# A change to a kernel

A Trainium2 kernel in Tile for eight cores. Each change is traced through the code before it is run; then its result is given, and at the end why.

## The inputs

From the reference program:

~~~python
D_MODEL = 1024
BATCH = 1
SEQ = 256
DEPTH = 2
GRID_W = 64
CTX_LEN = 256
D_A = 1024
CONV_W = 3
B_HEADS = 16
B_HEAD = 64
D_B = B_HEADS * B_HEAD
R_W = 64
R_A = 64
R_G = 128
GN_EPS = 64e-5
C_HEADS = 16
C_KV = 4
C_GROUP = C_HEADS // C_KV
HEAD_DIM = 64
WINDOW = 128
ATT_BLOCK = 128
ATT_SCALE = HEAD_DIM ** -0.5
ROPE_THETA = 10000.0
NEG_INF = -1e30
D_FF = 2816
NORM_EPS = 1e-6
N_BRANCH = 3
IN_SPLITS = (D_A, D_A, D_A, 3 * D_B, 2 * R_W, 2 * R_A, R_G,
             C_HEADS * HEAD_DIM, C_KV * HEAD_DIM, C_KV * HEAD_DIM, N_BRANCH * D_MODEL)
N_IN = sum(IN_SPLITS)
kernel_name = "hybrid_conv_rwkv7_swa_diffusion_trunk"
_drawn_inputs = setup_float32
def setup_float32(seed: int = 0) -> dict:
    key = jax.random.key(0)
    ks = iter(jax.random.split(key, 40))
    f = jnp.float32
    L = DEPTH
    def nrm(shape, scale):
        return jax.random.normal(next(ks), shape, f) * scale
    def gain(shape):
        return 1.0 + nrm(shape, 0.05)
    return {
        'x': nrm((BATCH, SEQ, D_MODEL), 1.0),
        'c': nrm((BATCH, D_MODEL), 1.0),
        'ctx': nrm((BATCH, CTX_LEN, D_MODEL), 1.0),
        'c_ctx': nrm((D_MODEL,), 1.0),
        'ada_w': nrm((L, D_MODEL, 6 * D_MODEL), 0.5 * D_MODEL ** -0.5),
        'ada_b': nrm((L, 6 * D_MODEL), 0.02),
        'norm1_g': gain((L, D_MODEL)),
        'w_in': nrm((L, D_MODEL, N_IN), D_MODEL ** -0.5),
        'conv_a_w': nrm((L, CONV_W, D_A), CONV_W ** -0.5),
        'a_out_w': nrm((L, D_A, D_MODEL), D_A ** -0.5),
        'rwkv_mu': jax.random.uniform(next(ks), (L, 2, 3 * D_B), f, 0.0, 0.4),
        'rwkv_w0': jax.random.uniform(next(ks), (L, 2, D_B), f, -6.0, -1.0),
        'rwkv_w2': nrm((L, 2, R_W, D_B), 0.5 * R_W ** -0.5),
        'rwkv_a0': nrm((L, 2, D_B), 0.1),
        'rwkv_a2': nrm((L, 2, R_A, D_B), R_A ** -0.5),
        'rwkv_g2': nrm((L, R_G, D_B), R_G ** -0.5),
        'rwkv_k_k': 0.85 + nrm((L, D_B), 0.05),
        'rwkv_k_a': gain((L, D_B)),
        'rwkv_r_k': nrm((L, B_HEADS, B_HEAD), 0.1),
        'rwkv_ln_g': gain((L, D_B)),
        'rwkv_ln_b': nrm((L, D_B), 0.02),
        'rwkv_out_w': nrm((L, D_B, D_MODEL), D_B ** -0.5),
        'attn_sink': nrm((L, C_HEADS), 0.5),
        'attn_out_w': nrm((L, C_HEADS * HEAD_DIM, D_MODEL), (C_HEADS * HEAD_DIM) ** -0.5),
        'w_o': nrm((L, D_MODEL, D_MODEL), D_MODEL ** -0.5),
        'norm2_g': gain((L, D_MODEL)),
        'ffn_up': nrm((L, D_MODEL, 2 * D_FF), D_MODEL ** -0.5),
        'ffn_conv': nrm((L, CONV_W, 2 * D_FF), CONV_W ** -0.5),
        'ffn_down': nrm((L, D_FF, D_MODEL), D_FF ** -0.5),
        'final_norm_g': gain((D_MODEL,)),
    }
def setup_float32(seed=0):
    import zlib
    import numpy as np
    out = dict(_drawn_inputs(seed))
    spreads = {}
    factors = {'rwkv_w2': 8.0,
     'rwkv_a0': 8.0,
     'rwkv_k_k': 4.118,
     'rwkv_k_a': 4.099,
     'rwkv_ln_g': 8.0,
     'rwkv_ln_b': 8.0,
     'attn_sink': 64.0,
     'norm2_g': 2.758}
    for name, (base, spread) in spreads.items():
        noise = np.random.default_rng([zlib.crc32(name.encode()), seed]).standard_normal(out[name].shape)
        drawn = base * np.exp(spread * noise) if base else spread * noise
        out[name] = __import__('jax').numpy.asarray(drawn.astype(out[name].dtype))
    for name, factor in factors.items():
        out[name] = (out[name] * factor).astype(out[name].dtype)
    return out
def setup_inputs():
    return {k: jnp.asarray(v).astype(jnp.bfloat16) for k, v in setup_float32(0).items()}
~~~

## The kernel

This version passes the check below. Parts that the changes do not touch are left out, as marked.

~~~python
import numpy as np
import ml_dtypes
import concourse.bass as bass
from concourse import mybir
from concourse.kernels.custom_comms.mesh import tile_mesh_allgather_device, tile_mesh_alltoall_device
A = mybir.AluOpType
F = mybir.ActivationFunctionType
BF = mybir.dt.bfloat16
F32 = mybir.dt.float32
C8 = ("core_a", "core_b", "hbm")
RG = [list(range(8))]
KAP = float(np.exp(-0.5) * 0.5)
NT = 256
NPR = 58
LEVELS = (2, 4, 8, 16, 32, 64)
def input_shard_spec():
    last3 = (None, None, C8)
    return {
        "conv_a_w": last3, "a_out_w": last3, "rwkv_out_w": last3, "attn_out_w": last3,
        "rwkv_w0": last3, "rwkv_a0": last3,
        "rwkv_w2": (None, None, None, C8), "rwkv_a2": (None, None, None, C8), "rwkv_g2": last3,
        "rwkv_k_k": (None, C8), "rwkv_k_a": (None, C8), "rwkv_r_k": (None, C8, None),
        "rwkv_ln_g": (None, C8), "rwkv_ln_b": (None, C8),
        "attn_sink": (None, C8), "ffn_down": (None, C8, None),
    }
# ... lines 26 to 32 left out
    def add(name, a):
        nonlocal n
        a = np.asarray(a, dtype=np.float32).reshape(128, -1)
        cols[name] = (n, a.shape[1])
        parts.append(a)
        n += a.shape[1]
# ... lines 39 to 95 left out
def kernel(tc, ins, outs):
    nc = tc.nc
    V, S, G, T = nc.vector, nc.scalar, nc.gpsimd, nc.tensor
    packed, ccols, rope_np = _consts()
    out = outs[0]
    from contextlib import ExitStack
    with ExitStack() as es:
        P = es.enter_context(tc.sbuf_pool(name="persist", bufs=1))
        W = es.enter_context(tc.sbuf_pool(name="work", bufs=2))
        PS = es.enter_context(tc.psum_pool(name="psum", bufs=1))
        body = _Body(tc, nc, ins, out, P, W, PS, packed, ccols, rope_np)
        body.run()
def _seq(*gens):
    for g in gens:
        if g is not None:
            yield from g
def _weave(*gens):
    live = []
    for g in gens:
        live.append(list(g) if isinstance(g, tuple) else [g, 1, 0])
    while live:
        for e in list(live):
            if e[2] > 0:
                e[2] -= 1
                continue
            for _ in range(e[1]):
                try:
                    next(e[0])
                except StopIteration:
                    live.remove(e)
                    break
        yield
def _drain(g):
    for _ in g:
        pass
class _Body:
    def __init__(self, tc, nc, ins, out, P, W, PS, packed, ccols, rope_np):
        self.tc, self.nc, self.ins, self.out = tc, nc, ins, out
        self.P, self.W, self.PS = P, W, PS
        self.packed, self.ccols, self.rope_np = packed, ccols, rope_np
        self.evn = 0
        self.uid = 0
    def pt(self, shape, dt=BF, name="p"):
        self.uid += 1
        return self.P.tile(list(shape), dt, name=f"{name}{self.uid}", tag=f"{name}{self.uid}")
    def wt(self, shape, tag, dt=BF, bufs=2):
        self.uid += 1
        return self.W.tile(list(shape), dt, name=f"{tag}_{self.uid}", tag=tag, bufs=bufs)
    def ps(self, shape, tag="mm", dt=F32):
        self.uid += 1
        bufs = {"mm": 3, "rk": 5}[tag]
        return self.PS.tile(list(shape), dt, name=f"ps_{tag}_{self.uid}", tag=tag, bufs=bufs)
    def c(self, name):
        o, n = self.ccols[name]
        return self.cst[:, o:o + n]
    def evac(self, o, i, scale=None):
        nc = self.nc
        self.evn ^= 1
        if self.evn:
            if scale is None:
                nc.scalar.activation(o, i, F.Copy)
            else:
                nc.scalar.activation(o, i, F.Copy, scale=scale)
        else:
            if scale is None:
                nc.vector.tensor_copy(o, i)
            else:
                nc.vector.tensor_scalar(out=o, in0=i, scalar1=scale, scalar2=None, op0=A.mult)
    def mmk(self, o, pairs):
        n = len(pairs)
        for i, (l, r) in enumerate(pairs):
            self.nc.tensor.matmul(o, l, r, start=(i == 0), stop=(i == n - 1))
    def setup(self):
        nc, ins = self.nc, self.ins
        sy, sc, G = nc.sync, nc.scalar, nc.gpsimd
        V, S, T = nc.vector, nc.scalar, nc.tensor
        pid = sy.partition_id()
# ... lines 173 to 176 left out
        ne = self.packed[0].shape[1]
        self.cst = self.pt([128, ne + self.packed[1].shape[1]], BF, "cst")
        self.rope = self.pt([128, 512], F32, "rope")
        rA = self.pt([44, 128], BF, "rowsA")
        rows = self.pt([96, 128], BF, "rowsB")
        V.memset(rows[:], 0.0)
        def prow(eng, r0, src, t=None):
            t = rows if t is None else t
            eng.dma_start(out=t[r0:r0 + src.shape[0], 0:src.shape[-1]], in_=src)
        xt, xo = {}, {}
        for s in "cl":
# ... lines 188 to 196 left out
        prow(sc, 16, ins["norm1_g"].rearrange("l (r q) -> (l r) q", q=128), rA)
        sc.dma_start(out=self.cst[:, 0:ne], in_=ce_d[:])
        sc.dma_start(out=xt["c"][:], in_=ins["ctx"][0].rearrange("(t p) c -> p t c", p=128))
        prow(G, 18, ins["rwkv_w0"].rearrange("l d q -> (l d) q"))
# ... lines 201 to 209 left out
        with self.tc.manual_schedule(engines={mybir.EngineType.SP}):
# ... lines 211 to 219 left out
            for i, w in enumerate((128, 128, 96)):
                prow(sy, 52 + 12 * i, ins["ffn_conv"].rearrange("l t (h q) -> (l t h) q", q=2816)[:, bass.ds(pid * 352 + i * 128, w)])
            self.load_w(0, 0)
            sy.dma_start(out=self.cst[:, ne:], in_=cst_d[:])
            sy.dma_start(out=self.rope[:], in_=rope_d[:])
            self.load_w(0, 1)
            self.load_ada(0, (2, 3, 4, 5))
            self.load_w(0, 2)
            self.load_w(0, 3)
        self.rows = rows
        self.rA = rA
        self.diag = {}
    def silu_c(self):
        nc = self.nc
        V, S, T, G = nc.vector, nc.scalar, nc.tensor, nc.gpsimd
        rA = self.rA
        ident = self.c("ident")
        cps = self.ps([128, 44], "rk", BF)
        T.transpose(cps[:], rA[:], ident[0:44, 0:44])
        cth = self.pt([128, 16], F32, "cth")
        S.activation(cth[:], cps[:, 0:16], F.Tanh, scale=0.5)
        ch2 = self.pt([128, 16], F32, "ch2")
        V.tensor_scalar(out=ch2[:], in0=cps[:, 0:16], scalar1=0.5, scalar2=None, op0=A.mult)
        self.sc = self.pt([128, 2, 8], BF, "scb")
        V.scalar_tensor_tensor(out=self.sc[:].rearrange("p v k -> p (v k)"), in0=cth[:], scalar=1.0, in1=ch2[:], op0=A.add, op1=A.mult)
# ... lines 245 to 253 left out
    def params(self):
        nc = self.nc
        V, T = nc.vector, nc.tensor
        pps = self.ps([128, 96], "rk", BF)
        T.transpose(pps[:], self.rows[:], self.c("ident")[0:96, 0:96])
        pt = self.PT
        V.tensor_copy(pt[:], pps[:])
        V.tensor_scalar(out=self.dvA[:], in0=pt[:, 18:26], scalar1=0.5, scalar2=None, op0=A.mult)
        V.tensor_scalar(out=self.dvK[:, 0, :], in0=pt[:, 28:30], scalar1=0.5, scalar2=None, op0=A.mult)
        V.tensor_scalar(out=self.dvK[:, 1, :], in0=pt[:, 28:30], scalar1=-0.5, scalar2=1.0, op0=A.mult, op1=A.add)
        V.tensor_scalar(out=self.dvG[:], in0=pt[:, 30:36], scalar1=0.5, scalar2=None, op0=A.mult)
        m = pt[:, 6:18].rearrange("p (l j e) -> p l j e", l=2, j=2)
        V.tensor_tensor(out=self.dvM[:], in0=m[:, :, 0, :], in1=m[:, :, 1, :], op=A.add)
        V.tensor_scalar(out=self.dvM[:], in0=self.dvM[:], scalar1=-1.0, scalar2=1.0, op0=A.mult, op1=A.add)
    def col(self, name, l, j=0):
        pt = self.PT
        i = {"w0": lambda: self.dvA[:, 2 * l + j:2 * l + j + 1], "a0": lambda: self.dvA[:, 4 + 2 * l + j:5 + 2 * l + j],
             "ka": lambda: self.dvK[:, 0, l:l + 1], "ka1": lambda: self.dvK[:, 1, l:l + 1],
             "rk": lambda: self.dvG[:, l:l + 1], "lng": lambda: self.dvG[:, 2 + l:3 + l], "lnb": lambda: self.dvG[:, 4 + l:5 + l],
             "kk": lambda: pt[:, 26 + l:27 + l],
             "n0": lambda: self.PA[:, 8 * l:8 + 8 * l], "n1": lambda: pt[:, 36 + 8 * l:44 + 8 * l],
             "adab": lambda: self.PA[:, 16 + 6 * l:22 + 6 * l], "fng": lambda: pt[:, 88:96],
             "conv": lambda: pt[:, 3 * l + j:3 * l + j + 1]}[name]
        return i()
    def load_ada(self, l, ms):
        wa = self.ins["ada_w"][l].rearrange("(k p) c -> p k c", p=128)
        for m in ms:
            if m % 2 == 0:
                self._ada_t = self.wt([128, 2, 8, 128], "gx", BF, 6)
            t = self._ada_t[:, m % 2]
            self.nc.sync.dma_start(out=t, in_=wa[:, :, bass.ds(self.pid * 128 + 1024 * m, 128)])
            self.ada[l][m] = t
    def load_w(self, l, part):
        nc, ins = self.nc, self.ins
        sy = nc.sync
        pid = self.pid
        kvh = pid // 2
        w = self.w[l]
        wi = ins["w_in"][l].rearrange("(k p) c -> p k c", p=128)
        def ld(nm, src, n, tag=None):
            w[nm] = self.wt([128, 8, n], tag or f"w{nm}", BF, 1)
            sy.dma_start(out=w[nm][:], in_=src)
        if part == 0:
            ld("lora", wi[:, :, 6144:6528], 384)
            big = self.wt([128, 3, 8, 128], "wrkv", BF, 1)
            self.wgate = big
            for j, nm in ((1, "k"), (0, "r"), (2, "v")):
                w[nm] = big[:, j]
                sy.dma_start(out=w[nm], in_=wi[:, :, bass.ds(pid * 128 + (3072 + 1024 * j), 128)])
            for nm, key in (("w2", "rwkv_w2"), ("a2", "rwkv_a2")):
                w[nm] = self.wt([128, 128], f"w{nm}", BF, 1)
                sy.dma_start(out=w[nm][:], in_=ins[key][l].rearrange("d r c -> (d r) c"))
        if part == 1:
            w["g2"] = self.wt([128, 128], "wg2", BF, 1)
            sy.dma_start(out=w["g2"][:], in_=ins["rwkv_g2"][l])
            kv = w["kv"] = self.wt([128, 8, 128], "wkv", BF, 1)
            sy.dma_start(out=kv[:, :, 0:64], in_=wi[:, :, bass.ds(kvh * 64 + 7552, 64)])
            sy.dma_start(out=kv[:, :, 64:128], in_=wi[:, :, bass.ds(kvh * 64 + 7808, 64)])
            ld("q", wi[:, :, bass.ds(pid * 128 + 6528, 128)], 128)
            w["sink"] = self.pt([128, 2], F32, f"sink{l}_")
            nc.gpsimd.dma_start(out=w["sink"][:], in_=ins["attn_sink"][l:l + 1, :].broadcast_to([128, 2]))
            big2 = self.wt([128, 3, 8, 128], "wA", BF, 1)
            for j, nm in enumerate(("cb", "cc", "cx")):
                w[nm] = big2[:, j]
                sy.dma_start(out=w[nm], in_=wi[:, :, bass.ds(pid * 128 + 1024 * j, 128)])
            big3 = self.wt([128, 3, 8, 128], "wB", BF, 1)
            for j, nm in enumerate(("ga", "gb", "gc")):
                w[nm] = big3[:, j]
                sy.dma_start(out=w[nm], in_=wi[:, :, bass.ds(pid * 128 + (8064 + 1024 * j), 128)])
        if part == 2:
            for nm, key in (("oa", "a_out_w"), ("oc", "attn_out_w"), ("ob", "rwkv_out_w")):
                ld(nm, ins[key][l].rearrange("(k p) c -> p k c", p=128), 128)
            w["wo"] = self.wt([128, 8, 1024], "wwo", BF, 1)
            sy.dma_start(out=w["wo"][:], in_=ins["w_o"][l].rearrange("(k p) c -> p k c", p=128))
        if part == 3:
            fu = ins["ffn_up"][l].rearrange("(k p) c -> p k c", p=128)
            ld("fv", fu[:, :, bass.ds(pid * 352 + 2816, 352)], 352)
            ld("fg", fu[:, :, bass.ds(pid * 352, 352)], 352, "wB")
            w["fd"] = self.wt([128, 3, 1024], "wA", BF, 1)
            fd = ins["ffn_down"][l]
            sy.dma_start(out=w["fd"][:, 0:2, :], in_=fd[0:256].rearrange("(k p) c -> p k c", p=128))
            sy.dma_start(out=w["fd"][0:96, 2, :], in_=fd[256:352])
    def build_diags(self, l, names, eng):
        ident = self.c("ident")
        pt = self.PT
        def mk(nm, cols_ap, n):
            t = self.wt([128, n, 128], f"dg{nm}", BF, 1)
            for j in range(n):
                eng.tensor_scalar(out=t[:, j, :], in0=ident, scalar1=cols_ap(j), scalar2=None, op0=A.mult)
            self.diag[(l, nm)] = t
        def mucol(j):
            sec, tap = j // 3, j % 3
            if tap == 1:
                return self.dvM[:, l, sec:sec + 1]
            i = 6 + l * 6 + (3 if tap == 2 else 0) + sec
            return pt[:, i:i + 1]
        def ffncol(j):
            half, i, tap = j // 9, (j % 9) // 3, j % 3
            o = 52 + 12 * i + l * 6 + tap * 2 + half
            return pt[:, o:o + 1]
        for nm in names:
            if nm == "mu":
                mk("mu", mucol, 9)
            elif nm == "conv":
                mk("conv", lambda j: self.col("conv", l, j), 3)
            else:
                mk("ffn", ffncol, 18)
    def ada_stage(self, l, ms, split=False):
        nc = self.nc
        T, V = nc.tensor, nc.vector
        n = len(ms)
        m0 = ms[0]
        ap = self.ps([128, 2 * n], "rk")
        for i, m in enumerate(ms):
            for k in range(8):
                T.matmul(ap[:, 2 * i:2 * i + 2], self.ada[l][m][:, k, :], self.sc[:, :, k], start=(k == 0), stop=(k == 7))
        mine = self.pt([128, n, 2], F32, f"mmine{l}{m0}_")
        V.tensor_tensor(out=mine[:], in0=ap[:].rearrange("p (m v) -> p m v", v=2),
                        in1=self.col("adab", l)[:, m0:m0 + n].unsqueeze(2).to_broadcast([128, n, 2]), op=A.add)
        mods = self.pt([128, 8, n, 2], F32, f"mods{l}{m0}_")
        tile_mesh_allgather_device(self.tc, mods[:], mine[:], "R p m v -> S p R m v", replica_groups=RG)
        self._ada = (l, ms, mods)
        if not split:
            self.ada_recv()
    def ada_recv(self):
        V = self.nc.vector
        l, ms, mods = self._ada
        if not hasattr(self, "mod"):
            self.mod = {(a, b): {} for a in range(2) for b in "cl"}
        for v, s in ((0, "l"), (1, "c")):
            d = self.mod[(l, s)]
            for i, m in enumerate(ms):
                j = m // 3
                if l == 1 and s == "c" and j == 1:
# ... lines 388 to 394 left out
                else:
                    if j == 0:
                        gh = self.pt([128, 8], F32, f"gh{l}{s}_")
                        V.tensor_scalar(out=gh[:], in0=mods[:, :, i, v], scalar1=0.5, scalar2=None, op0=A.mult)
                        d["g0"] = gh[:]
                    else:
                        d["g1"] = mods[:, :, i, v]
    def rsq(self, x, n, mul, eps, dt=BF, pn=128):
        V = self.nc.vector
        v = self.wt([pn, n], f"rqv{n}", F32, 3)
        V.tensor_scalar(out=v[:], in0=x, scalar1=mul, scalar2=eps, op0=A.mult, op1=A.add)
        I32 = mybir.dt.int32
        y = self.wt([pn, n], f"rqy{n}", F32, 6)
        V.tensor_scalar(out=y[:].bitcast(I32), in0=v[:].bitcast(I32), scalar1=-0.5, scalar2=float(0x5f3759df), op0=A.mult, op1=A.add)
        for it in range(2):
            u = self.wt([pn, n], f"rqu{n}", F32, 4)
            V.tensor_tensor(out=u[:], in0=y[:], in1=y[:], op=A.mult)
            V.scalar_tensor_tensor(out=u[:], in0=u[:], scalar=-0.5, in1=v[:], op0=A.mult, op1=A.mult)
            y2 = self.wt([pn, n], f"rqy{n}" if it == 0 else f"rqo{n}{dt}", F32 if it == 0 else dt, 6 if it == 0 else 3)
            V.scalar_tensor_tensor(out=y2[:], in0=u[:], scalar=1.5, in1=y[:], op0=A.add, op1=A.mult)
            y = y2
        return y
    def head_rsq(self, sq, eps, tag="mm"):
        T = self.nc.tensor
        p = self.ps([128, 4], "rk")
        for t in range(2):
            T.matmul(p[:, 2 * t:2 * t + 2], sq[:, t * 128:(t + 1) * 128], self.c("bone2"), start=True, stop=True)
        y = self.rsq(p[:], 4, eps[0], eps[1])
        o = self.ps([128, NT], tag)
        for t in range(2):
            for hh in range(2):
                T.matmul(o[hh * 64:hh * 64 + 64, t * 128:(t + 1) * 128], y[:, 2 * t + hh:2 * t + hh + 1].to_broadcast([128, 64]), self.c("ident"), start=True, stop=True)
        return o
    def norm_first(self, s):
        nc = self.nc
        V, S, T = nc.vector, nc.scalar, nc.tensor
        ident = self.c("ident")
        xt = self.xt[s]
        xn = self.xn[s]
# ... lines 434 to 440 left out
        for k in range(0, 8, 4):
            p = self.ps([128, 4, 256], "mm" if s == "c" else "rk", BF)
            for kk in range(4):
                for t in range(2):
                    T.transpose(p[:, kk, t * 128:(t + 1) * 128], xn[:, t, (k + kk) * 128:(k + kk + 1) * 128], ident)
            tp.append(p)
        return tp
    def res_first(self):
        nc = self.nc
        po = self.ps([128, 8, 64], "rk", BF)
        for k in range(8):
            nc.tensor.transpose(po[:, k, :], self.xo[:, k * 128:(k + 1) * 128], self.c("ident")[0:64, 0:64])
        self.xres = {}
        for i, s in enumerate("cl"):
            xf = self.wt([128, 8, 32], f"xr{s}", F32, 2)
            nc.vector.tensor_copy(xf[:], po[:, :, 32 * i:32 * i + 32])
            self.xres[s] = xf
    def mod_first(self, s, tp):
        nc = self.nc
        m = self.mod[(0, s)]
        h = self.wt([128, 8, NT], "h", BF, 2)
        self.hl = getattr(self, "hl", {})
        for k in range(8):
            i = tp[k // 4][:, k % 4, :]
            if k % 2 == 0:
                nc.vector.tensor_scalar(out=h[:, k, :], in0=i, scalar1=m["gs0"][:, k:k + 1], scalar2=m["sh0"][:, k:k + 1], op0=A.mult, op1=A.add)
            else:
                nc.scalar.activation(h[:, k, :], i, F.Identity, scale=m["gs0"][:, k:k + 1], bias=m["sh0"][:, k:k + 1])
        return [h[:, k, :] for k in range(8)]
    def sumsq_rstd(self, x2, dt):
        nc = self.nc
        sq = self.wt([128, 8, 32], "s", BF, 11)
        nc.scalar.activation(sq[:], x2[:], F.Square)
        pc = self.ps([32, 1], "mm")
        self.mmk(pc[:], [(sq[:, k, :], self.c("ones")[:, 0:1]) for k in range(8)])
        return self.rsq(pc[:], 1, 1.0 / 1024, 1e-6, dt, 32)
    def norm_mod(self, l, s, j, hs):
        nc = self.nc
        V, S, T, G = nc.vector, nc.scalar, nc.tensor, nc.gpsimd
        m = self.mod[(l, s)]
        x2 = self.xres[s]
        y = self.sumsq_rstd(x2, BF)
        bc = lambda c: c.unsqueeze(2).to_broadcast([128, 8, 32])
        xg = self.wt([128, 8, 32], "sf", F32, 3)
        G.tensor_tensor(out=xg[:], in0=x2[:], in1=bc(m[f"gs{j}"][:]), op=A.mult)
        yield
        p = self.ps([128, 32], "mm")
        T.matmul(p[:], y[:, 0:1].to_broadcast([32, 128]), self.c("ident")[0:32, 0:32], start=True, stop=True)
        hx = self.wt([128, 8, 32], "sf", F32, 3)
        V.tensor_tensor(out=hx[:], in0=xg[:], in1=p[:].unsqueeze(1).to_broadcast([128, 8, 32]), op=A.mult)
        ho = self.wt([128, 8, 32], "s", BF, 11)
        V.tensor_tensor(out=ho[:], in0=hx[:], in1=bc(m[f"sh{j}"]), op=A.add)
        h = self.wt([128, 8, NT], "h", BF, 2)
        tile_mesh_allgather_device(self.tc, h[:], ho[:].rearrange("p k t -> p (k t)"), "R p f -> S p R f", replica_groups=RG, stream=s)
        hv = h[:].rearrange("p r (k t) -> p r k t", k=8)
        hs[s] = [hv[:, :, k, :] for k in range(8)]
        yield
    def proj(self, w, h, c0=0, cn=128):
        p = self.ps([cn, NT], "mm")
        self.mmk(p[:], [(w[:, k, c0:c0 + cn], h[k]) for k in range(8)])
        return p
    def tconv(self, dg, j0, x, w=128, tag="mm"):
        T = self.nc.tensor
        p = self.ps([w, NT], tag)
        T.matmul(p[:], dg[0:w, j0 + 1, 0:w], x[:], start=True, stop=False)
        T.matmul(p[:, 1:NT], dg[0:w, j0, 0:w], x[:, 0:NT - 1], start=False, stop=False)
        T.matmul(p[:, 0:NT - 1], dg[0:w, j0 + 2, 0:w], x[:, 1:NT], start=False, stop=True)
        return p
    def rwkv_prep(self, l, s, H, full, R):
        nc = self.nc
        V, S, T, G = nc.vector, nc.scalar, nc.tensor, nc.gpsimd
# ... lines 512 to 518 left out
        yield
        mu = self.diag[(l, "mu")]
        xk = self.wt([128, NT], "s", BF, 11)
        S.activation(xk[:], self.proj(w["k"], h)[:], F.Copy)
        yield
        th, tha = [], []
        for d in range(2):
            wp = self.ps([128, NT], "mm")
            T.matmul(wp[:], w["w2"][d * 64:d * 64 + 64, :], tw[d * 64:d * 64 + 64, :], start=True, stop=True)
            t = self.wt([128, NT], "sf", F32, 3)
            S.activation(t[:], wp[:], F.Tanh, scale=0.5, bias=self.col("w0", l, d))
            th.append(t)
            yield
        kp = self.tconv(mu, 3, xk)
        k = self.wt([128, NT], "k", BF, 1)
        S.activation(k[:], kp[:], F.Copy)
# ... lines 535 to 537 left out
        for d in range(2):
            wp2 = self.ps([128, NT], "mm")
            T.matmul(wp2[:], w["a2"][d * 64:d * 64 + 64, :], al[d * 64:d * 64 + 64, :], start=True, stop=True)
            t2 = self.wt([128, NT], f"tha{d}", BF, 1)
            S.activation(t2[:], wp2[:], F.Tanh, scale=0.5, bias=self.col("a0", l, d))
# ... lines 543 to 549 left out
        V.scalar_tensor_tensor(out=kk[:], in0=k[:], scalar=self.col("kk", l), in1=rs[:], op0=A.mult, op1=A.mult)
        yield
        E = []
        for d in range(2):
            C = self.wt([128, 2, 130], f"C{d}", F32, 1)
            z = 0 if d == 0 else 128
            G.memset(C[:, :, z:z + 1], 0.0)
            for c in range(2):
                src = th[d][:, c * 128:(c + 1) * 128]
                if d == 0:
                    V.tensor_tensor_scan(C[:, c, 1:129], self.ones_f[:], src, 0.0, A.add, A.add)
                else:
                    V.tensor_tensor_scan(C[:, c, 0:128][:, ::-1], self.ones_f[:], src[:, ::-1], 0.0, A.add, A.add)
            cm = self.wt([128, 2, 2], f"cm{d}", F32)
            G.tensor_scalar(out=cm[:, 0, :], in0=C[:, :, 64], scalar1=KAP, scalar2=None, op0=A.mult)
# ... lines 565 to 576 left out
            yield
        rp = self.tconv(mu, 0, xr)
        r = self.wt([128, NT], "r", BF, 1)
        S.activation(r[:], rp[:], F.Copy)
# ... lines 581 to 586 left out
        for d in range(2):
            E1, E2, pe, pm, o = E[d]
            AR = self.wt([128, 2, 2, 128], f"AR{d}")
            BK = self.wt([128, 2, 2, 128], f"BK{d}")
# ... lines 591 to 609 left out
        vtp = self.ps([128, 2, 128], "mm", BF)
# ... lines 611 to 621 left out
            bp = self.ps([128, NT], "mm")
# ... lines 623 to 627 left out
    def rwkv_g(self, l, s, h, out):
        nc = self.nc
        w = self.w[l]
        gt = self.wt([128, NT], "s", BF, 11)
        nc.scalar.activation(gt[:], self.proj(w["lora"], h, 256)[:], F.Tanh, scale=0.5)
        nc.vector.tensor_scalar(out=gt[:], in0=gt[:], scalar1=1.0, scalar2=None, op0=A.add)
        gp = self.ps([128, NT], "mm")
        nc.tensor.matmul(gp[:], w["g2"][:], gt[:], start=True, stop=True)
        g = self.wt([128, NT], "g")
        nc.scalar.activation(g[:], gp[:], F.Copy)
        out[s] = g
        yield
    def rwkv_inv(self, sets, out):
        nc = self.nc
        V, S, T, G = nc.vector, nc.scalar, nc.tensor, nc.gpsimd
        ident = self.c("ident")
        Q = {}
        for s, d, R in sets:
            AR, BK = R[d]["AR"], R[d]["BK"]
            X = self.wt([128, 4, 4, 128], f"X{d}", BF, 2)
# ... lines 648 to 661 left out
            TT = self.wt([128, 4, 128], f"TT{d}", BF, 2)
# ... lines 663 to 671 left out
        def pre(s, d, R):
            AR, BK, vt = R[d]["AR"], R[d]["BK"], R["vt"]
            X = Q[(s, d)]["X"]
# ... lines 675 to 689 left out
        def sel(t, b, odd):
            return t.rearrange("p q (n e b) -> p q n e b", e=2, b=b)[:, :, :, 1 if odd else 0, :]
        for b in LEVELS:
            last = b == LEVELS[-1]
            n = 64 // b
            for s, d, R in sets:
                D = Q[(s, d)]
# ... lines 697 to 708 left out
            for s, d, R in sets:
                D = Q[(s, d)]
# ... lines 711 to 725 left out
        for s, d, R in sets:
            D0 = Q[(s, d)]
            X, TT, rhs, BKt = D0["X"], D0["TT"], D0["rhs"], D0["BKt"]
            AR = R[d]["AR"]
# ... lines 730 to 733 left out
            U = self.wt([128, 4, 128], f"U{d}", BF, 2)
# ... lines 735 to 744 left out
            GT = self.wt([128, 2, 64], f"GT{d}", BF, 2)
# ... lines 746 to 750 left out
    def rwkv_indep(self, l, s, R, DD, full):
        nc = self.nc
        V, S, T = nc.vector, nc.scalar, nc.tensor
        vt = R["vt"]
        for d in range(2):
            D = DD[(s, d)]
# ... lines 757 to 765 left out
        if full:
            py = self.ps([128, 2, 128], "rk")
            for c in range(2):
                for hh in range(2):
# ... lines 770 to 772 left out
                    for d in range(2):
                        D = DD[(s, d)]
# ... lines 775 to 781 left out
    def chain_step(self, R, D, d, c, Ss, nxt_pm):
        nc = self.nc
        V, T, G = nc.vector, nc.tensor, nc.gpsimd
# ... lines 785 to 796 left out
        V.scalar_tensor_tensor(out=n[:], in0=p[:], scalar=sc[:, 0:1], in1=bs[:], op0=A.mult, op1=A.add)
        return n
    def rwkv_out(self, l, s, R, Ds, Sst, gg, eb):
        nc = self.nc
        V, S, T = nc.vector, nc.scalar, nc.tensor
        g1 = self.wt([128, NT], "s", BF, 11)
        S.activation(g1[:], gg[s][:], F.Copy, scale=self.col("lng", l))
        b1 = self.wt([128, NT], "s", BF, 11)
        V.scalar_tensor_tensor(out=b1[:], in0=R["bon"][:], scalar=self.col("lnb", l), in1=gg[s][:], op0=A.add, op1=A.mult)
        py = self.ps([128, 2, 128], "rk")
        for c in range(2):
            for hh in range(2):
                hs = slice(hh * 64, hh * 64 + 64)
                self.mmk(py[hs, c, :], [(Sst[d][c][hs, :], Ds[d]["Q"][hs, c, :]) for d in range(2) if Sst[d][c] is not None])
        yb = self.wt([128, 2, 128], "s", BF, 11)
        V.tensor_tensor(out=yb[:], in0=py[:], in1=R["yi"][:], op=A.add)
        yield
        pc = self.ps([128, NT], "mm")
        T.matmul(pc[:], self.c("center"), yb[:].rearrange("p c t -> p (c t)"), start=True, stop=True)
        ysq = self.wt([128, NT], "s", BF, 11)
        S.activation(ysq[:], pc[:], F.Square)
        yc = self.wt([128, NT], "s", BF, 11)
        V.tensor_tensor(out=yc[:], in0=pc[:], in1=g1[:], op=A.mult)
        yield
        rs = self.head_rsq(ysq, (1.0 / 64, 64e-5))
        yield
        t1 = self.wt([128, NT], "s", BF, 11)
        V.tensor_tensor(out=t1[:], in0=rs[:], in1=yc[:], op=A.mult)
        yr = self.wt([128, NT], "yr")
        V.tensor_tensor(out=yr[:], in0=t1[:], in1=b1[:], op=A.add)
        eb[s] = self.gather(yr[:], "eb", s)
        yield
    def att_kv(self, l, s, h):
        nc = self.nc
        V, S, T = nc.vector, nc.scalar, nc.tensor
# ... lines 832 to 841 left out
        pd = self.ps([128, NT], "mm")
# ... lines 843 to 848 left out
            pr = self.ps([128, NT], "mm")
# ... lines 850 to 854 left out
        pv = self.ps([128, 2, 128], "mm", BF)
# ... lines 856 to 859 left out
    def rope_apply(self, p, dst, scale):
        nc = self.nc
        V, S, T = nc.vector, nc.scalar, nc.tensor
        x = self.wt([128, NT], "s", BF, 11)
        S.activation(x[:], p[:], F.Copy, scale=scale)
        pr = self.ps([128, NT], "mm")
        T.matmul(pr[:], self.c("perm"), x[:], start=True, stop=True)
        t = self.wt([128, NT], "s", BF, 11)
        V.tensor_tensor(out=t[:], in0=x[:], in1=self.rope[:, 0:NT], op=A.mult)
        t2 = self.wt([128, NT], "s", BF, 11)
        V.tensor_tensor(out=t2[:], in0=pr[:], in1=self.rope[:, NT:2 * NT], op=A.mult)
        V.tensor_tensor(out=dst, in0=t[:], in1=t2[:], op=A.add)
    def attn(self, l, s, h, ec):
        nc = self.nc
        V, S, T = nc.vector, nc.scalar, nc.tensor
        w = self.w[l]
        ident = self.c("ident")
# ... lines 877 to 887 left out
        def unit(t, hh):
            hs = slice(hh * 64, hh * 64 + 64)
            p = self.ps([128, 512], "mm")
# ... lines 891 to 909 left out
            pT = self.ps([128, 4, 128], "mm", BF)
# ... lines 911 to 915 left out
            po = self.ps([128, 64], "mm")
# ... lines 917 to 919 left out
            if hh == 1:
                pt = self.ps([128, 128], "mm", BF)
                T.transpose(pt[:], obs[t][:].rearrange("p a b -> p (a b)"), ident)
                V.tensor_copy(yt[:, t * 128:(t + 1) * 128], pt[:])
                yield
# ... lines 925 to 928 left out
    def conv_branch(self, l, s, h, ea):
        nc = self.nc
        V, S, T = nc.vector, nc.scalar, nc.tensor
# ... lines 932 to 936 left out
        V.tensor_tensor(out=z[:], in0=self.proj(w["cx"], h)[:], in1=ac[:], op=A.mult)
# ... lines 938 to 940 left out
        yield
        p = self.tconv(self.diag[(l, "conv")], 0, z)
        y = self.wt([128, NT], "yconv")
        V.tensor_tensor(out=y[:], in0=p[:], in1=ab[:], op=A.mult)
        ea[s] = self.gather(y[:], "ea", s)
        yield
    def gates(self, l, s, h, out):
        r = out[s] = []
        for nm in ("ga", "gb", "gc"):
            t = self.wt([128, NT], f"{nm}t{s}", BF, 1)
            self.nc.scalar.activation(t[:], self.proj(self.w[l][nm], h)[:], F.Tanh, scale=0.5)
            r.append(t)
            yield
    def gather(self, mine, tag, s, bufs=2):
        e = self.wt([128, 8, NT], "gx", BF, 6)
        tile_mesh_allgather_device(self.tc, e[:], mine, "R p f -> S p R f", replica_groups=RG, stream=s)
        return e
    def merge(self, l, s, gts, eas, ebs, ecs):
        nc = self.nc
        V, S, T = nc.vector, nc.scalar, nc.tensor
        w = self.w[l]
        ts = []
        gt, ea, eb, ec = gts[s], eas[s], ebs[s], ecs[s]
        for nm, e, g in (("oa", ea, gt[0]), ("oc", ec, gt[2]), ("ob", eb, gt[1])):
            p = self.ps([128, NT], "mm")
            self.mmk(p[:], [(w[nm][:, k, :], e[:, k, :]) for k in range(8)])
            t = self.wt([128, NT], "s", BF, 11)
            V.scalar_tensor_tensor(out=t[:], in0=g[:], scalar=1.0, in1=p[:], op0=A.add, op1=A.mult)
            ts.append(t)
            yield
        m1 = self.wt([128, NT], "s", BF, 11)
        V.tensor_tensor(out=m1[:], in0=ts[0][:], in1=ts[1][:], op=A.add)
        m2 = self.wt([128, NT], "s", BF, 11)
        V.tensor_tensor(out=m2[:], in0=m1[:], in1=ts[2][:], op=A.add)
        em = self.wt([128, 8, 32], "em", BF, 2)
        tile_mesh_alltoall_device(self.tc, em[:], m2[:].rearrange("p (r t) -> p r t", r=8), replica_groups=RG, stream=s)
        yield
        p = self.ps([128, 8, 32], "mm")
        for m in range(8):
            self.mmk(p[:, m, :], [(w["wo"][:, k, m * 128:(m + 1) * 128], em[:, k, :]) for k in range(8)])
        self.resid(s, p, self.mod[(l, s)]["g0"])
        yield
    def resid(self, s, p, g):
        V = self.nc.vector
        t = self.wt([128, 8, 32], "sf", F32, 3)
        V.tensor_tensor(out=t[:], in0=p[:], in1=g.unsqueeze(2).to_broadcast([128, 8, 32]), op=A.mult)
        x2 = self.wt([128, 8, 32], f"xr{s}", F32, 2)
        V.tensor_tensor(out=x2[:], in0=t[:], in1=self.xres[s][:], op=A.add)
        self.xres[s] = x2
    def ffn(self, l, s, hs):
        nc = self.nc
        V, S, T = nc.vector, nc.scalar, nc.tensor
        w = self.w[l]
        dg = self.diag[(l, "ffn")]
        acts = []
        h = hs[s]
        for i, n in enumerate((128, 128, 96)):
            us = []
            for half, nm in enumerate(("fg", "fv")):
                u = self.wt([n, NT], "s", BF, 11)
                self.evac(u[:], self.proj(w[nm], h, i * 128, n)[:])
                us.append(u)
                yield
            pg = self.tconv(dg, i * 3, us[0], n)
            th = self.wt([n, NT], "s", BF, 11)
            S.activation(th[:], pg[:], F.Tanh, scale=0.5)
            sg = self.wt([n, NT], "s", BF, 11)
            V.scalar_tensor_tensor(out=sg[:], in0=th[:], scalar=1.0, in1=pg[:], op0=A.add, op1=A.mult)
            pv = self.tconv(dg, 9 + i * 3, us[1], n)
            a = self.wt([n, NT], f"fa{i}", BF, 1)
            V.tensor_tensor(out=a[:], in0=pv[:], in1=sg[:], op=A.mult)
            acts.append((a, n))
            yield
        pd = self.wt([128, 8, 8, 32], "gx", BF, 6)
        for m in range(0, 8, 2):
            p = self.ps([128, 2, NT], "mm")
            for j in range(2):
                self.mmk(p[:, j, :], [(w["fd"][0:n, i, (m + j) * 128:(m + j + 1) * 128], a[:]) for i, (a, n) in enumerate(acts)])
            self.evac(pd[:, :, m:m + 2, :], p[:].rearrange("p m (r t) -> p r m t", r=8), 0.5)
            yield
        rd = self.wt([128, 8, NT], "gx", BF, 6)
        tile_mesh_alltoall_device(self.tc, rd[:], pd[:].rearrange("p r m t -> p r (m t)"), replica_groups=RG, stream=s)
        yield
        p = self.ps([128, 8, 32], "mm")
        self.mmk(p[:].rearrange("p k t -> p (k t)"), [(self.c("ident"), rd[:, k, :]) for k in range(8)])
        self.resid(s, p, self.mod[(l, s)]["g1"])
        yield
    def final(self):
        nc = self.nc
        V, S, T = nc.vector, nc.scalar, nc.tensor
        ident = self.c("ident")
        x2 = self.xres["l"]
        y = self.sumsq_rstd(x2, F32)
        xs = self.wt([128, 8, 32], "s", BF, 11)
        V.tensor_tensor(out=xs[:], in0=x2[:], in1=self.col("fng", 0).unsqueeze(2).to_broadcast([128, 8, 32]), op=A.mult)
        p = self.ps([32, 8, 128], "mm", BF)
        for k in range(8):
            T.transpose(p[:, k, :], xs[:, k, :], ident)
        o = self.wt([32, 1024], "xown", BF, 1)
        pf = p[:].rearrange("p k d -> p (k d)")
        S.activation(o[:, 0:512], pf[:, 0:512], F.Copy, scale=y[:, 0:1])
        V.tensor_scalar(out=o[:, 512:1024], in0=pf[:, 512:1024], scalar1=y[:, 0:1], scalar2=None, op0=A.mult)
        e = self.wt([32, 8, 1024], "wwo", BF, 1)
        tile_mesh_allgather_device(self.tc, e[:], o[:], "R p f -> S p R f", replica_groups=RG, stream="l")
        nc.sync.dma_start(out=self.out[0].rearrange("(r p) f -> p r f", p=32), in_=e[:])
# ... lines 1046 to 1059 left out
    def layer_env(self):
        return dict(R={"c": {}, "l": {}}, DD={}, g={}, ea={}, eb={}, ec={}, gt={}, xg={}, h2={}, xn={}, Sst={})
    def stream(self, l, s, h, E, full):
        R, DD, Sst = E["R"], E["DD"], E["Sst"]
        yield from self.rwkv_prep(l, s, h, full, R[s])
        E["prep_" + s] = True
        inv = self.rwkv_inv([(s, d, R[s]) for d in range(2)], DD)
        if full:
            fill = _seq(self.conv_branch(l, s, h[s], E["ea"]), self.att_kv(l, s, h[s]),
                        _weave(self.attn(l, s, h[s], E["ec"]), self.gates(l, s, h[s], E["gt"])), self.rwkv_g(l, s, h[s], E["g"]))
        else:
            fill = self.att_kv(l, s, h[s])
        yield from _weave(inv, fill)
        yield from self.rwkv_indep(l, s, R[s], DD, full)
        while not ("prep_l" in E and "prep_c" in E):
            yield
        yield from self.chain(s, R, DD, Sst, s == "l")
        if not full:
            return
        Ds = [DD[(s, d)] for d in range(2)]
        Ss = [{c: Sst[(s, d, c)] for c in range(2)} for d in range(2)]
        yield from self.rwkv_out(l, s, R[s], Ds, Ss, E["g"], E["eb"])
        yield from self.merge(l, s, E["gt"], E["ea"], E["eb"], E["ec"])
        yield from self.norm_mod(l, s, 1, E["h2"])
        yield from self.ffn(l, s, E["h2"])
    def run(self):
        nc = self.nc
        self.setup()
        tps, h = {}, {}
        eng = mybir.EngineType
        with self.tc.manual_schedule(engines={eng.PE, eng.DVE, eng.Activation, eng.Pool}):
            self.silu_c()
            self.ada_stage(0, (0, 1), split=True)
            for s in ("c", "l"):
                tps[s] = self.norm_first(s)
            self.ada_recv()
            h["c"] = self.mod_first("c", tps["c"])
            self.params()
            self.build_diags(0, ("mu", "conv"), nc.vector)
            h["l"] = self.mod_first("l", tps["l"])
        self.res_first()
        self.build_diags(0, ("ffn",), nc.gpsimd)
        E0, E1 = self.layer_env(), self.layer_env()
        h1 = {}
        def prog(s):
            yield from self.stream(0, s, h, E0, True)
            if s == "c":
                self.ada_stage(1, range(6))
                self.build_diags(1, ("mu", "conv"), nc.gpsimd)
            else:
                self.load_w(1, 1)
                self.load_w(1, 2)
            yield from self.norm_mod(1, s, 0, h1)
            if s == "l":
                self.load_w(1, 3)
                self.build_diags(1, ("ffn",), nc.gpsimd)
            yield from self.stream(1, s, h1, E1, s == "l")
        def extra():
            for _ in range(60):
                yield
            self.ada_stage(0, (2, 3, 4, 5))
            for _ in range(20):
                yield
            self.load_w(1, 0)
            self.load_ada(1, range(6))
        _drain(_weave(prog("c"), (prog("l"), 1, 20), extra()))
        self.final()
~~~

## The check

Each version is built for the chip and then run in the instruction-level simulator with its race detector on. The run must end, and the outputs must be finite and agree with the reference within bounds. A version can fail by a data race, a semaphore race, a deadlock, NaN or inf, wrong values, a read of memory that it has not written, or a refusal by the build. The simulator fills memory that was never written with NaN and refuses most reads of bytes that still belong to an earlier tile. Tile gives a tile its slot at its first write; tiles of one tag take their slots in the order in which the code first writes them, while other ready work may be reordered; a deadlock over slots is found when the kernel is built.

## Change 1, to the kernel above

~~~diff
--- before.py
+++ after.py
@@ -275,15 +275,23 @@
              "adab": lambda: self.PA[:, 16 + 6 * l:22 + 6 * l], "fng": lambda: pt[:, 88:96],
              "conv": lambda: pt[:, 3 * l + j:3 * l + j + 1]}[name]
         return i()
-    def load_ada(self, l, ms):
+    def after(self, region, src):
+        if src is not None:
+            self.nc.gpsimd.tensor_copy(region, src)
+    def warm(self, n):
+        p = self.ps([128, 512], "mm")
+        for _ in range(n):
+            self.nc.tensor.matmul(p[:], self.c("ident"), self.cst[:, 0:512], start=True, stop=True)
+    def load_ada(self, l, ms, gate=None):
         wa = self.ins["ada_w"][l].rearrange("(k p) c -> p k c", p=128)
         for m in ms:
             if m % 2 == 0:
                 self._ada_t = self.wt([128, 2, 8, 128], "gx", BF, 6)
             t = self._ada_t[:, m % 2]
+            self.after(t[0:1, 0, 0:1], gate)
             self.nc.sync.dma_start(out=t, in_=wa[:, :, bass.ds(self.pid * 128 + 1024 * m, 128)])
             self.ada[l][m] = t
-    def load_w(self, l, part):
+    def load_w(self, l, part, gate=None):
         nc, ins = self.nc, self.ins
         sy = nc.sync
         pid = self.pid
@@ -292,6 +300,7 @@
         wi = ins["w_in"][l].rearrange("(k p) c -> p k c", p=128)
         def ld(nm, src, n, tag=None):
             w[nm] = self.wt([128, 8, n], tag or f"w{nm}", BF, 1)
+            self.after(w[nm][0:1, 0, 0:1], gate)
             sy.dma_start(out=w[nm][:], in_=src)
         if part == 0:
             ld("lora", wi[:, :, 6144:6528], 384)
@@ -299,14 +308,18 @@
             self.wgate = big
             for j, nm in ((1, "k"), (0, "r"), (2, "v")):
                 w[nm] = big[:, j]
+                self.after(w[nm][0:1, 0, 0:1], gate)
                 sy.dma_start(out=w[nm], in_=wi[:, :, bass.ds(pid * 128 + (3072 + 1024 * j), 128)])
             for nm, key in (("w2", "rwkv_w2"), ("a2", "rwkv_a2")):
                 w[nm] = self.wt([128, 128], f"w{nm}", BF, 1)
+                self.after(w[nm][0:1, 0:1], gate)
                 sy.dma_start(out=w[nm][:], in_=ins[key][l].rearrange("d r c -> (d r) c"))
         if part == 1:
             w["g2"] = self.wt([128, 128], "wg2", BF, 1)
             sy.dma_start(out=w["g2"][:], in_=ins["rwkv_g2"][l])
             kv = w["kv"] = self.wt([128, 8, 128], "wkv", BF, 1)
+            self.after(kv[0:1, 0, 0:1], gate)
+            self.after(kv[0:1, 0, 64:65], gate)
             sy.dma_start(out=kv[:, :, 0:64], in_=wi[:, :, bass.ds(kvh * 64 + 7552, 64)])
             sy.dma_start(out=kv[:, :, 64:128], in_=wi[:, :, bass.ds(kvh * 64 + 7808, 64)])
             ld("q", wi[:, :, bass.ds(pid * 128 + 6528, 128)], 128)
@@ -315,15 +328,18 @@
             big2 = self.wt([128, 3, 8, 128], "wA", BF, 1)
             for j, nm in enumerate(("cb", "cc", "cx")):
                 w[nm] = big2[:, j]
+                self.after(w[nm][0:1, 0, 0:1], gate)
                 sy.dma_start(out=w[nm], in_=wi[:, :, bass.ds(pid * 128 + 1024 * j, 128)])
             big3 = self.wt([128, 3, 8, 128], "wB", BF, 1)
             for j, nm in enumerate(("ga", "gb", "gc")):
                 w[nm] = big3[:, j]
+                self.after(w[nm][0:1, 0, 0:1], gate)
                 sy.dma_start(out=w[nm], in_=wi[:, :, bass.ds(pid * 128 + (8064 + 1024 * j), 128)])
         if part == 2:
             for nm, key in (("oa", "a_out_w"), ("oc", "attn_out_w"), ("ob", "rwkv_out_w")):
                 ld(nm, ins[key][l].rearrange("(k p) c -> p k c", p=128), 128)
             w["wo"] = self.wt([128, 8, 1024], "wwo", BF, 1)
+            self.after(w["wo"][0:1, 0, 0:1], gate)
             sy.dma_start(out=w["wo"][:], in_=ins["w_o"][l].rearrange("(k p) c -> p k c", p=128))
         if part == 3:
             fu = ins["ffn_up"][l].rearrange("(k p) c -> p k c", p=128)
@@ -404,15 +420,16 @@
         v = self.wt([pn, n], f"rqv{n}", F32, 3)
         V.tensor_scalar(out=v[:], in0=x, scalar1=mul, scalar2=eps, op0=A.mult, op1=A.add)
         I32 = mybir.dt.int32
-        y = self.wt([pn, n], f"rqy{n}", F32, 6)
-        V.tensor_scalar(out=y[:].bitcast(I32), in0=v[:].bitcast(I32), scalar1=-0.5, scalar2=float(0x5f3759df), op0=A.mult, op1=A.add)
-        for it in range(2):
-            u = self.wt([pn, n], f"rqu{n}", F32, 4)
-            V.tensor_tensor(out=u[:], in0=y[:], in1=y[:], op=A.mult)
-            V.scalar_tensor_tensor(out=u[:], in0=u[:], scalar=-0.5, in1=v[:], op0=A.mult, op1=A.mult)
-            y2 = self.wt([pn, n], f"rqy{n}" if it == 0 else f"rqo{n}{dt}", F32 if it == 0 else dt, 6 if it == 0 else 3)
-            V.scalar_tensor_tensor(out=y2[:], in0=u[:], scalar=1.5, in1=y[:], op0=A.add, op1=A.mult)
-            y = y2
+        z = self.wt([pn, n], f"rqy{n}", F32, 6)
+        V.tensor_scalar(out=z[:].bitcast(I32), in0=v[:].bitcast(I32), scalar1=-0.5, scalar2=float(0x5f11343f), op0=A.mult, op1=A.add)
+        u = self.wt([pn, n], f"rqu{n}", F32, 4)
+        V.tensor_tensor(out=u[:], in0=z[:], in1=z[:], op=A.mult)
+        w = self.wt([pn, n], f"rqu{n}", F32, 4)
+        V.tensor_tensor(out=w[:], in0=u[:], in1=v[:], op=A.mult)
+        q = self.wt([pn, n], f"rqu{n}", F32, 4)
+        V.scalar_tensor_tensor(out=q[:], in0=w[:], scalar=-2.25338966, in1=w[:], op0=A.add, op1=A.mult)
+        y = self.wt([pn, n], f"rqo{n}{dt}", dt, 3)
+        V.scalar_tensor_tensor(out=y[:], in0=q[:], scalar=2.28257592, in1=z[:], op0=A.add, op1=A.mult)
         return y
     def head_rsq(self, sq, eps, tag="mm"):
         T = self.nc.tensor
@@ -1078,9 +1095,19 @@
             return
         Ds = [DD[(s, d)] for d in range(2)]
         Ss = [{c: Sst[(s, d, c)] for c in range(2)} for d in range(2)]
+        if (l, s) in ((0, "c"), (1, "l")):
+            self.build_diags(l, ("ffn",), self.nc.gpsimd)
         yield from self.rwkv_out(l, s, R[s], Ds, Ss, E["g"], E["eb"])
         yield from self.merge(l, s, E["gt"], E["ea"], E["eb"], E["ec"])
         yield from self.norm_mod(l, s, 1, E["h2"])
+        if l == 0:
+            g = E["h2"][s][0][0:1, 0, 0:1]
+            if s == "c":
+                self.load_ada(1, range(6), g)
+                self.load_w(1, 0, g)
+                self.build_diags(1, ("mu", "conv"), self.nc.gpsimd)
+            else:
+                self.load_w(1, 1, g)
         yield from self.ffn(l, s, E["h2"])
     def run(self):
         nc = self.nc
@@ -1098,29 +1125,20 @@
             self.build_diags(0, ("mu", "conv"), nc.vector)
             h["l"] = self.mod_first("l", tps["l"])
         self.res_first()
-        self.build_diags(0, ("ffn",), nc.gpsimd)
         E0, E1 = self.layer_env(), self.layer_env()
         h1 = {}
         def prog(s):
             yield from self.stream(0, s, h, E0, True)
             if s == "c":
                 self.ada_stage(1, range(6))
-                self.build_diags(1, ("mu", "conv"), nc.gpsimd)
-            else:
-                self.load_w(1, 1)
-                self.load_w(1, 2)
             yield from self.norm_mod(1, s, 0, h1)
             if s == "l":
-                self.load_w(1, 3)
-                self.build_diags(1, ("ffn",), nc.gpsimd)
+                self.load_w(1, 2, h1["l"][0][0:1, 0, 0:1])
+                self.load_w(1, 3, h1["l"][0][0:1, 0, 0:1])
             yield from self.stream(1, s, h1, E1, s == "l")
         def extra():
             for _ in range(60):
                 yield
             self.ada_stage(0, (2, 3, 4, 5))
-            for _ in range(20):
-                yield
-            self.load_w(1, 0)
-            self.load_ada(1, range(6))
         _drain(_weave(prog("c"), (prog("l"), 1, 20), extra()))
         self.final()
~~~

### Trace

1. Diff, in order.
 - New helpers: `after` (a one-element Pool copy) and `warm` (an "mm" PSUM tile).
 - `load_ada` and `load_w` take `gate`. Tags touched are gx, wlora, wrkv, ww2, wa2, wkv, wq, wA, wB, woa/woc/wob, wwo and wfv.
 - `rsq`: two Newton steps become one polynomial step (rqv, rqy, rqu, rqo).
 - `stream`: the ffn diagonals are built before `rwkv_out`. The layer 1 loads and the mu/conv diagonals sit between `norm_mod` and `ffn`.
 - `run`: the old loads and builds go. Parts 2 and 3 follow `norm_mod(1,"l")`, and `extra` ends after `ada_stage(0,...)`.

2. `warm` has no printed caller, so it takes no PSUM slot.

3. Gate shape and engine. `hs[s]` holds `hv[:, :, k, :]`, shape [128, 8, 32], so `[0][0:1, 0, 0:1]` is [1, 1] BF16. `t[0:1, 0, 0:1]`, `w[nm][0:1, 0, 0:1]`, `w[nm][0:1, 0:1]` and `kv[0:1, 0, 64:65]` are also [1, 1]. Both sides are SBUF at partition 0, and the skill page on GPSIMD bars that engine from PSUM only. The allgather writes the gate source before `hs[s]` is set.

4. Does a gate value survive in a weight? Each copied element lies inside the DMA that follows. For kv, element 0 is under `kv[:, :, 0:64]` and element 64 under `kv[:, :, 64:128]`. For ada, index 0 of the `m % 2` half is under its own DMA. The DMA overlaps the Pool write, so Tile orders it behind that write. g2, sink and fd stay ungated and are fully rewritten where read (`fd[0:96, 2]` is all that n=96 reads).

5. `rsq` arithmetic. z is the bit-trick guess, u = z², w = u·v = v·z². Then q = (w − 2.25338966)·w and y = (q + 2.28257592)·z.
 - Test v = 1: bits 0x3f800000 = 1065353216, half 532676608. 0x5f11343f is about 1594963007, so z bits are about 1062286399, which is 0x3f51343f, z ≈ 0.8172.
 - w ≈ 0.6678; q ≈ 0.6678·(−1.5856) ≈ −1.0589; y ≈ 1.2237·0.8172 ≈ 1.0000.
 - Test v = 2: bits 0x40000000, half 536870912, z bits about 1058092095 = 0x3f11343f, z ≈ 0.5672. w ≈ 0.6434, q ≈ −1.0359, y ≈ 1.2467·0.5672 ≈ 0.7071. Correct.
 - Test v = 3: the mantissa half-step gives z bits about 1055994943, z ≈ 0.4422. w ≈ 0.5865, q ≈ −0.9776, y ≈ 1.3050·0.4422 ≈ 0.5770 against 0.57735, a relative error under 1e-3. Small beside BF16 rounding; the F32 use in `final` feeds a BF16 output.

6. `rsq` slots. rqu has 4 buffers and three tiles per call; each is read by the next op only. rqy holds one. The returned `rqo{n}{dt}` tag existed with 3 buffers. The local name `w` shadows nothing used there.

7. ffn diagonals. Who writes `self.diag[(0,"ffn")]` before `ffn(0,"l")`? The c stream does, before its `rwkv_out`, and l is held back 20 rounds, so the key exists. For layer 1, c returns at `if not full`, and l builds its own. The layer 1 tile has tag dgffn with one buffer; its predecessor's readers, both layer 0 ffns, were already traced.

8. mu/conv diagonals of layer 1 are built at c's position after `norm_mod`. Readers of the layer 0 tiles are prep and `conv_branch`. c passed `while not ("prep_l" in E ...)`, so prep of l is traced. `conv_branch` is first in the fill after prep. Keys carry the layer, so no lookup crosses.

9. Are the loads traced before use? Let T be c's first `rwkv_out` round. `rwkv_out` yields 4, `merge` 5, `norm_mod` 2, so load_ada and part 0 come at T+11. `ada_stage(1)` comes after ffn (9+4+1+1), about T+26. Part 1 comes from l at about T+31, if l trails by 20. c's layer 1 `att_kv` begins only after a full prep, which starts near T+28. `rwkv_prep` yields many times, though some of its lines are left out. Parts 2 and 3 precede `stream(1,"l")`.

10. Part 1 is now traced before `ffn(0,"l")`, which reads fd (wA) and fg (wB), each with one buffer. Is this a cycle? The new wA tile waits for release of fd, whose readers are both layer 0 ffns. These read h2, diagonals and weights, and none reads a layer 1 part 1 tile. The setup already has this form: `load_w(0, 3)` writes fg into wB before the gate matmuls are traced. The blocked copies are on Pool; other ready Pool work may pass them.

11. h has two buffers. `norm_mod(1,"c")` can take the slot that h2 c does not hold; h2 l, traced after it, can then take the slot of h2 c, freed after ffn c and the gate copies. Those copies need gx slots and the old lora/wrkv/w2/a2 tiles, whose readers are layer 0 prep and `rwkv_g`; none needs h1. For l, h1 waits on copies into wA/wB, hence on ffn(0), which does not need h1. Part 3's fg copy from h1 l waits on `gates(1,"l")`, whose h1 is live. The next h (layer 1 ffn) can use h1 c's slot. No cycle.

12. gx has six buffers. Three ada tiles live from T+11 to `ada_stage(1)`. With ea_l and ec_l that is five, and pd_c at T+20 makes six. eb_l (about T+23) can use ea_l's slot once the oa matmul of l runs; rd_c (T+24) would then want ec_l's slot. The final mm tile of `ffn(c)` needs rd_c, while l's oc matmul uses a later mm tile. That would be a tight cycle if the streams sit exactly so and no ada tile can free its slot first. The lag hangs on `chain`, `rwkv_inv` and `attn`, whose lines are left out. In the passing code the same three tiles were loaded near round 80, and necessarily before `ada_stage(1)` at T+26, so they too were held across most of this window. The exact order cannot be fixed; it stays the open risk.

13. The removed `extra` tail took load calls only. `ada_stage(0,(2,3,4,5))` keeps round 60, so `g0` still appears as before. No tile grows: the tags used with a gate all existed at the same sizes. Persistent sink tiles stay one per layer.

14. Weighing. Arithmetic, shapes, coverage and key order all close. The riskiest new access is the copy into wA/wB ahead of layer 0 ffn; it closes because ffn reads nothing of layer 1. The gx pressure of step 12 is possible, not shown, and would appear as a build deadlock. The forecast is a pass, with deadlock as the alternative.

Verdict before the run: it passes the check (chance of passing: 69 in 100).

### Result

The version passed the check.

## Why change 1 passed

A near version was refused by the build:

~~~text
AssertionError: assertion failed: matches!(ap.space(py)?, MemoryType::SB | MemoryType::PSUM)
~~~

From that version to this one:

~~~diff
--- before.py
+++ after.py
@@ -283,5 +283,5 @@
         for _ in range(n):
             self.nc.tensor.matmul(p[:], self.c("ident"), self.cst[:, 0:512], start=True, stop=True)
-    def load_ada(self, l, ms, src=None):
+    def load_ada(self, l, ms, gate=None):
         wa = self.ins["ada_w"][l].rearrange("(k p) c -> p k c", p=128)
         for m in ms:
@@ -289,8 +289,8 @@
                 self._ada_t = self.wt([128, 2, 8, 128], "gx", BF, 6)
             t = self._ada_t[:, m % 2]
-            self.after(t[0:1, 0, 0:1], src)
+            self.after(t[0:1, 0, 0:1], gate)
             self.nc.sync.dma_start(out=t, in_=wa[:, :, bass.ds(self.pid * 128 + 1024 * m, 128)])
             self.ada[l][m] = t
-    def load_w(self, l, part, src=None):
+    def load_w(self, l, part, gate=None):
         nc, ins = self.nc, self.ins
         sy = nc.sync
@@ -301,5 +301,5 @@
         def ld(nm, src, n, tag=None):
             w[nm] = self.wt([128, 8, n], tag or f"w{nm}", BF, 1)
-            self.after(w[nm][0:1, 0, 0:1], src)
+            self.after(w[nm][0:1, 0, 0:1], gate)
             sy.dma_start(out=w[nm][:], in_=src)
         if part == 0:
@@ -309,9 +309,9 @@
             for j, nm in ((1, "k"), (0, "r"), (2, "v")):
                 w[nm] = big[:, j]
-                self.after(w[nm][0:1, 0, 0:1], src)
+                self.after(w[nm][0:1, 0, 0:1], gate)
                 sy.dma_start(out=w[nm], in_=wi[:, :, bass.ds(pid * 128 + (3072 + 1024 * j), 128)])
             for nm, key in (("w2", "rwkv_w2"), ("a2", "rwkv_a2")):
                 w[nm] = self.wt([128, 128], f"w{nm}", BF, 1)
-                self.after(w[nm][0:1, 0:1], src)
+                self.after(w[nm][0:1, 0:1], gate)
                 sy.dma_start(out=w[nm][:], in_=ins[key][l].rearrange("d r c -> (d r) c"))
         if part == 1:
@@ -319,6 +319,6 @@
             sy.dma_start(out=w["g2"][:], in_=ins["rwkv_g2"][l])
             kv = w["kv"] = self.wt([128, 8, 128], "wkv", BF, 1)
-            self.after(kv[0:1, 0, 0:1], src)
-            self.after(kv[0:1, 0, 64:65], src)
+            self.after(kv[0:1, 0, 0:1], gate)
+            self.after(kv[0:1, 0, 64:65], gate)
             sy.dma_start(out=kv[:, :, 0:64], in_=wi[:, :, bass.ds(kvh * 64 + 7552, 64)])
             sy.dma_start(out=kv[:, :, 64:128], in_=wi[:, :, bass.ds(kvh * 64 + 7808, 64)])
@@ -329,10 +329,10 @@
             for j, nm in enumerate(("cb", "cc", "cx")):
                 w[nm] = big2[:, j]
-                self.after(w[nm][0:1, 0, 0:1], src)
+                self.after(w[nm][0:1, 0, 0:1], gate)
                 sy.dma_start(out=w[nm], in_=wi[:, :, bass.ds(pid * 128 + 1024 * j, 128)])
             big3 = self.wt([128, 3, 8, 128], "wB", BF, 1)
             for j, nm in enumerate(("ga", "gb", "gc")):
                 w[nm] = big3[:, j]
-                self.after(w[nm][0:1, 0, 0:1], src)
+                self.after(w[nm][0:1, 0, 0:1], gate)
                 sy.dma_start(out=w[nm], in_=wi[:, :, bass.ds(pid * 128 + (8064 + 1024 * j), 128)])
         if part == 2:
@@ -340,5 +340,5 @@
                 ld(nm, ins[key][l].rearrange("(k p) c -> p k c", p=128), 128)
             w["wo"] = self.wt([128, 8, 1024], "wwo", BF, 1)
-            self.after(w["wo"][0:1, 0, 0:1], src)
+            self.after(w["wo"][0:1, 0, 0:1], gate)
             sy.dma_start(out=w["wo"][:], in_=ins["w_o"][l].rearrange("(k p) c -> p k c", p=128))
         if part == 3:
~~~

The place most easily broken is the nested `ld(nm, src, n, tag=None)` in `load_w`. Its second parameter is the DRAM slice of the weight. The gate value must reach `self.after(w[nm][0:1, 0, 0:1], gate)` under a name that `ld` does not rebind, and the enclosing parameter `gate` does that.

In the near version the outer parameter was also called `src`. Inside `ld` that name meant the weight slice, for example `wi[:, :, 6144:6528]`. So `after` saw a value that is not None and issued `self.nc.gpsimd.tensor_copy(region, src)` with a DRAM operand, even on ungated calls such as `self.load_w(0, 0)` in setup. The message says that the operand's space must be SB or PSUM, which fits that copy. It names no line, but the pair differs only by renaming a parameter, and the renaming changes what a call receives only inside `ld`. The deciding rule, that this operand may not be DRAM, comes from the message; the shadowing comes from the code.

With `gate`, setup calls pass None and no copy is made. Gated calls pass a [1, 1] element of the gathered `h` tile in SBUF. Each gated element lies inside the weight DMA that follows, so the copied value is overwritten before any matmul reads it.

On a chip. No chip run of this version is shown, and a pass in the simulator leaves that open.

The trace in hindsight. Steps 3 and 4 decide it: SBUF gates and full overwrite. Step 3 never asks whether `ld`'s own `src` could reach `after`, the near version's fault.

Step 12 is false in saying the ada tiles in the passing code were loaded "necessarily before `ada_stage(1)` at T+26, so they too were held across most of this window": being before T+26 does not place them before T+11, and the old window is not fixed by the printed lines.

Step 9's "`att_kv` begins only after a full prep" holds, since `_weave(inv, fill)` follows prep. Steps 9 and 12 rest on round counts with left-out lines. The pass settles step 12's slot doubt and step 5's fit for these inputs; v = 1 and 2 recompute as stated. Step 5 is false for v = 3: the bits 1055994943 are 0x3ef1343f, which is z ≈ 0.4711 and not 0.4422. Then w ≈ 0.6658, q ≈ −1.0570 and y ≈ 0.5774, so the fit is closer there than the step says, and its conclusion stands.

To carry over. When a helper gains an optional operand that is passed down through nested functions, check in each inner function that the name still means the outer value, and that the value lies in a memory the engine's instruction accepts.
